# A change to a kernel

A Trainium2 kernel in raw Bass. Each change is traced through the code before it is run; then its result is given, and at the end why.

## The inputs

From the reference program:

~~~python
D_MODEL = 1024
BATCH = 1
SEQ = 512
DEPTH = 2
N_MIXERS = 2
CHUNK = 64
RMS_EPS = 1e-6
RWKV_HEAD = 64
RWKV_HEADS = D_MODEL // RWKV_HEAD
DECAY_LORA = max(32, int(round(1.8 * D_MODEL ** 0.5 / 32)) * 32)
A_LORA = max(32, int(round(1.8 * D_MODEL ** 0.5 / 32)) * 32)
GATE_LORA = max(32, int(round(0.6 * D_MODEL ** 0.8 / 32)) * 32)
GN_EPS = 64e-5
N_SHIFT_MIX = 6
SGU_BLOCK = 128
D_SGU = D_MODEL
SGU_GROUPS = 8
SGU_GROUP_DIM = D_SGU // SGU_GROUPS
LN_EPS = 1e-5
D_FF = -(-8 * D_MODEL // (3 * 256)) * 256
N_A = (DEPTH + 1) // N_MIXERS + (0 if N_MIXERS == 2 else 0)
N_B = DEPTH // N_MIXERS
DEPTH_2 = 1
D_MIX = D_MODEL
MLA_HEADS = 4
MLA_NOPE = 128
MLA_ROPE = 64
MLA_QK = MLA_NOPE + MLA_ROPE
MLA_V = 128
MLA_Q_LORA = 384
MLA_KV_LORA = 256
DIFF_HEADS = 4
DIFF_DQK = 64
DIFF_DV = 2 * DIFF_DQK
IN_MLA = MLA_Q_LORA + MLA_KV_LORA + MLA_ROPE
IN_DIFF_Q = DIFF_HEADS * 2 * DIFF_DQK
IN_DIFF_V = DIFF_HEADS * DIFF_DV
IN_COLS = IN_MLA + 2 * IN_DIFF_Q + IN_DIFF_V
def setup_inputs(seed=0):
    out = dict(first_inputs(seed))
    for name, value in second_inputs(seed + 1).items():
        if name != "x":
            out[name + "_2"] = value
    return out
def setup_inputs(seed=0):
    import zlib
    import numpy as np
    out = dict(_drawn_inputs(seed))
    spreads = {}
    factors = {'rwkv_w1': 2.992,
     'rwkv_w2': 2.965,
     'rwkv_gn_b': 2.947,
     'sgu_b_in': 4.106,
     'sgu_ln_b': 7.747,
     'ada_b_2': 8.0,
     'norm1_g_2': 8.0,
     'mla_q_lat_g_2': 8.0,
     'mla_w_q_up_2': 8.0,
     'mla_kv_lat_g_2': 8.0,
     'mla_w_kv_up_2': 5.291,
     'mla_q_g_2': 8.0,
     'mla_k_g_2': 8.0,
     'diff_q_g_2': 8.0,
     'diff_k_g_2': 8.0,
     'diff_lq1_2': 64.0,
     'diff_lk1_2': 64.0,
     'diff_lq2_2': 8.0,
     'diff_lk2_2': 8.0,
     'diff_subln_g_2': 8.0,
     'norm2_g_2': 8.0,
     'peer_w_q_2': 5.805,
     'peer_sub_keys_2': 5.794,
     'peer_u_2': 6.44,
     'peer_v_2': 5.791}
    for name, (base, spread) in spreads.items():
        noise = np.random.default_rng([zlib.crc32(name.encode()), seed]).standard_normal(out[name].shape)
        drawn = base * np.exp(spread * noise) if base else spread * noise
        out[name] = __import__('jax').numpy.asarray(drawn.astype(out[name].dtype))
    for name, factor in factors.items():
        out[name] = (out[name] * factor).astype(out[name].dtype)
    return out
~~~

## The kernel

This version passes the check below. Parts that the changes do not touch are left out, as marked.

~~~python
from contextlib import ExitStack
import numpy as np
import concourse.bass as bass
from concourse import mybir
F32 = mybir.dt.float32
R32 = mybir.dt.float32r
U8 = mybir.dt.uint8
U32 = mybir.dt.uint32
ALU = mybir.AluOpType
ACT = mybir.ActivationFunctionType
AX = mybir.AxisListType
T = 512
D = 1024
# ... lines 14 to 17 left out
AT_X, AT_RAW, AT_SPLIT, AT_PHASE, AT_CONST = 0, 16, 32, 56, 194
AHEAD = 2
NJ = 128
# ... lines 21 to 27 left out
class Events:
# ... lines 29 to 35 left out
    def up(self, name, *key, by=1):
        self.count[name] = self.values[(name, *key)] = self.count.get(name, 0) + by
        return self.sem(name), by
    def at(self, name, *key):
        if self.table is None:
            return None, 1
        name, *key = self.also.get((name, *key), (name, *key))
        return self.sem(name), self.table[(name, *key)]
    def same(self, event, other):
        self.also[event] = other
# ... lines 46 to 50 left out
    def wait_ge(self, sem, value):
        if self.met.get(id(sem), 0) < value:
            self.eng.wait_ge(sem, value)
            self.met[id(sem)] = value
# ... lines 55 to 62 left out
        self.n, self.by, self.left = 0, {}, [()] * len(self.aps)
# ... lines 64 to 66 left out
        before, self.left[i], self.by[key] = self.left[i], left, i
# ... lines 68 to 73 left out
    def plan(self, name, W, n_rows, n0, n1, split=True):
# ... lines 75 to 89 left out
def program(nc, I, out, ctx):
    ev = Events(lambda name: ctx.enter_context(nc.semaphore(name)))
    up, at = ev.up, ev.at
    def place(name, kb, shape, dt=F32):
        return nc.alloc_sbuf_tensor_at(name, shape, dt, offset=BASE + kb * KB)
    views = {}
    def f(name, kb, cols):
        if (name, kb, cols) not in views:
            views[name, kb, cols] = place(f"{name}_{kb}_{cols}", AT_PHASE + kb, [128, cols])
        return views[name, kb, cols][:, :]
# ... lines 100 to 110 left out
    banks = Banks([ctx.enter_context(nc.psum_tensor(f"bank{i}", [128, 512], F32))[:, :] for i in range(8)])
# ... lines 112 to 122 left out
    gb0 = sb("gb0", [128, D])[:, :]
# ... lines 124 to 163 left out
    N_PIECES = len(st.pieces)
# ... lines 165 to 181 left out
    def fetcher(sp, on_sp):
        done = [0]
        def fetch(upto):
            while done[0] < min(upto, N_PIECES):
# ... lines 186 to 191 left out
                sp.dma_start(raw_of(c), src).then_inc(*up(f"w in {c % 4}", c, by=16))
        return fetch
    def caster(act, on_act):
        done = [0]
        def cast(upto):
            while done[0] < min(upto, N_PIECES):
# ... lines 198 to 202 left out
                if split_at[c] >= 3:
                    on_act.wait_ge(*at("w used", split_order[split_at[c] - 3]))
                act.copy(parts_of(c)[0], raw_of(c)).then_inc(*up("w rounded", c))
        return cast
    def subtracter(dve, on_dve):
        done = [0]
        def rest(upto):
            while done[0] < min(upto, N_PIECES):
# ... lines 211 to 214 left out
                on_dve.wait_ge(*at("w rounded", c))
# ... lines 216 to 218 left out
    def tiles_of(kind, groups):
        got = []
        for gi, (g0, gw, _) in enumerate(groups):
            if kind == "F":
                got.append([(gi, q, g0 - groups[0][0] + j, min(128, gw - j)) for q, j in enumerate(range(0, gw, 128))])
# ... lines 224 to 226 left out
    def pe_gemm(pe, on_pe, kind, plan, operand, ready, emptied, beside=None):
# ... lines 228 to 230 left out
        for gi, (g0, gw, group) in enumerate(groups):
            tiles = tiles_of(kind, groups)[gi]
            got = [banks.take((plan, gi, q), *emptied(gi, q)) for _, q, _, _ in tiles]
            for c in group:
# ... lines 235 to 241 left out
                for (_, q, j, m), (b, before) in zip(tiles, got):
                    for k in range(k0, k0 + kn):
# ... lines 244 to 249 left out
                        for n, (a, y) in enumerate(three):
# ... lines 251 to 259 left out
                if c == group[-1]:
                    ev.same(("w used", c), ("tile full", plan, gi, tiles[-1][1]))
                else:
                    t.then_inc(*up("w used", c))
# ... lines 264 to 266 left out
    def evac_gemm(kind, plan, ahead, take, beside=None):
        groups = st.plans[plan]
        at_piece = 0
        for gi, (_, _, group) in enumerate(groups):
# ... lines 271 to 277 left out
    def last_piece(plan, k=None, group=-1):
        group = st.plans[plan][group][2]
        for c in group:
            if k is not None and st.pieces[c][3] <= k < st.pieces[c][3] + st.pieces[c][4]:
                return ("w used", c)
        return ("w used", group[-1])
    def normed(b, tt):
        return ("rows normed dve" if tt % 2 else "rows normed act", b, tt)
    def act_rows(act, on_act, b, rows, x_ready, rows_free=()):
        add = 2 if 1 <= b <= 4 else 0
        for s in range(4 + add + 3):
            for tt in range(min(3, s), -1, -1):
# ... lines 290 to 307 left out
                elif step == 2 and tt % 2 == 0:
                    on_act.wait_ge(*at("row rstd", b, tt))
                    act.activation(rows[:, tt, :], X[:, tt, :], ACT.Copy,
                                   scale=c).then_inc(*up("rows normed act", b, tt))
    def dve_rows(dve, on_dve, b, rows, o=None, half_done=None, x_free=()):
        add = 2 if 1 <= b <= 4 else 0
# ... lines 314 to 353 left out
    def act_parts(act, on_act, b, dst, gain, shifted=None, dst_free=()):
        for ft in range(KD):
            for what in dst_free:
                on_act.wait_ge(*at(*what))
            if shifted is None:
                on_act.wait_ge(*at("bank full", "rows", b, ft))
                act.activation(dst[0][:, ft, :], banks["rows", b, ft], ACT.Copy,
                               scale=gain(ft)).then_inc(*up("x rounded", "norm", b, ft))
            else:
                on_act.wait_ge(*at("norm shifted", b, ft))
                act.copy(dst[0][:, ft, :], shifted[ft % 2]).then_inc(*up("x rounded", "norm", b, ft))
    def dve_parts(dve, on_dve, b, dst, gain, shift=None, shifted=None):
        for ft in range(KD + 1):
            if shift is None and ft < KD:
                on_dve.wait_ge(*at("x rounded", "norm", b, ft))
# ... lines 369 to 377 left out
            if shift is not None and ft:
                on_dve.wait_ge(*at("x rounded", "norm", b, ft - 1))
# ... lines 380 to 392 left out
    def dve_post(dve, on_dve, b, plan, o, o_free):
        def take(gi, q, n0, n):
            for what in o_free:
                on_dve.wait_ge(*at(*what))
            on_dve.wait_ge(*at("gb0 in", b))
            on_dve.wait_ge(*at("post squares", b, gi, q))
            dve.tensor_tensor(o[:, q, n0:n0 + n], banks[plan, gi, q], gb0[:, n0:n0 + n],
# ... lines 400 to 409 left out
    lo_mid = [gb0[:, 0:512], gb0[:, 512:1024]]
# ... lines 411 to 417 left out
    MID = {"w1": ACT.Tanh, "a1": ACT.Copy, "g1": ACT.Sigmoid}
# ... lines 419 to 471 left out
    def act_decays(act, on_act, k):
# ... lines 473 to 479 left out
        act.activation(pt_[1], pt_[1], ACT.Exp, scale=-1.0).then_inc(*up("decays act", k, 1))
        act.activation(pt_[2], lw[:, k, :], ACT.Exp).then_inc(*up("decays act", k, 2))
        act.activation(se[:, k, :], se[:, k, :], ACT.Exp).then_inc(*up("decays act", k, 3))
    def dve_decays(dve, on_dve, n):
# ... lines 484 to 519 left out
        dve.tensor_tensor(p4, p4, sv[:, k].unsqueeze(2).to_broadcast([128, 4, 128]),
                          ALU.subtract).then_inc(*did("centred"))
        on_dve.wait_ge(*have("centred"))
        dve.tensor_tensor(lw[:, k, :], pt_[1], lw[:, k, :], ALU.subtract).then_inc(*did("before"))
# ... lines 524 to 558 left out
    def act_mix(act, on_act, i):
        for k in range(KD):
# ... lines 561 to 563 left out
            act.copy(xs[0][:, k, :], mt[k % 2]).then_inc(*up("x rounded", "mix", i, k))
    def act_project(act, on_act, cast):
        act_rows(act, on_act, 0, rows0, lambda tt: [(f"x in {tt}",)])
        on_act.wait_ge(*at("constants in"))
        for ft in range(0, KD, 2):
            on_act.wait_ge(*at("bank full", "rows", 0, ft))
            act.activation(h[:, ft, :], banks["rows", 0, ft], ACT.Copy, scale=vec("ng00", ft)).then_inc(*up("h", ft))
        for i in PROJ_ORDER:
            plan = PROJ[i]
            act_mix(act, on_act, i)
            def take(gi, q, n0, n):
                j = 4 * gi + q
                if j % 2 == 0:
                    on_act.wait_ge(*at("tile full", plan, gi, q))
                    if plan == "v":
                        on_act.wait_ge(*at("mix", 2, KD - 1))
                        act.copy(v_[:, q, n0:n0 + n], banks[plan, gi, q]).then_inc(*up("copied act", plan, j))
                    else:
                        act.copy((k_ if plan == "k" else r_)[:, j, :],
# ... lines 583 to 606 left out
        def take_g2(gi, q, n0, n):
            if q % 2 == 0:
                on_act.wait_ge(*at("tile full", "g2", gi, q))
                on_act.wait_ge(*at("decays dve", KD - 1, "all"))
                act.copy(gg[:, 4 * gi + q, :], banks["g2", gi, q]).then_inc(*up("copied act", "g2", 4 * gi + q))
        evac_gemm("F", "g2", cast, take_g2)
    def dve_mix(dve, on_dve, i):
# ... lines 614 to 622 left out
        for k in range(KD):
            if k + 1 < KD:
                mix(k + 1)
            on_dve.wait_ge(*at("x rounded", "mix", i, k))
# ... lines 627 to 685 left out
    first_set = [{n: f(f"{n}{q}", kb + 2 * i, 512).rearrange("p (h x) -> p h x", h=4) for i, n in enumerate(NAMES)}
                 for q, kb in enumerate((32, 48))]
# ... lines 688 to 696 left out
    id4 = ident.unsqueeze(1).to_broadcast([128, 4, 128])
    DECAYED = [("decays dve", KD - 1, "all"), ("decays act", KD - 1, 3)]
    def mk(i, n=4):
        return masks[:, i, :].unsqueeze(1).to_broadcast([128, n, 128])
    def chunk(g):
        return slice(g // 2 * 128, (g // 2 + 1) * 128)
    def pairs(g):
# ... lines 704 to 712 left out
    def pe_scan(pe, on_pe):
        for what in DECAYED:
            on_pe.wait_ge(*at(*what))
        def grid(g, name, q):
# ... lines 717 to 721 left out
            for i, pf in enumerate(pairs(g)):
# ... lines 723 to 735 left out
        def total(ga):
# ... lines 737 to 739 left out
            on_pe.wait_ge(*at("ada used", st.plans["ada", ga][0][2][3]))
# ... lines 741 to 747 left out
        for g in range(NG):
# ... lines 749 to 759 left out
            for li in range(1, 7):
                for u, (q, hv) in enumerate(UNITS):
# ... lines 762 to 770 left out
                for u, (q, hv) in enumerate(UNITS):
# ... lines 772 to 792 left out
            for i, pf in enumerate(pairs(g)):
# ... lines 794 to 812 left out
            for i, pf in enumerate(pairs(g)):
# ... lines 814 to 824 left out
            for i, pf in enumerate(pairs(g)):
# ... lines 826 to 837 left out
            if ch < 3:
# ... lines 839 to 843 left out
                for i, pf in enumerate(pairs(g)):
# ... lines 845 to 852 left out
            else:
                ev.same(("state full", g), ("y full", g))
    def act_scan(act, on_act):
# ... lines 856 to 859 left out
        def eye(g):
            for q in range(2):
                if g:
                    on_act.wait_ge(*at(*levels_end(g - 1)))
                act.copy(sets[g][q]["XT"], id4).then_inc(*up("xt eye", g, q))
        def turned(g, li, u):
            q, hv = UNITS[u]
            on_act.wait_ge(*at("turn full", g, li, u))
            act.copy(sets[g][q]["XT" if li else "X"][:, 2 * hv:2 * hv + 2, :],
# ... lines 869 to 878 left out
        for g in range(NG):
            ch, gp = divmod(g, 2)
            if gp == 0:
                for name, dst in (("b", bkT[ch % 2][0]), ("k", bkT[ch % 2][1])):
# ... lines 883 to 885 left out
                    act.copy(dst[:, 0:512], banks["bk", name, ch, 0]).then_inc(*up("bk", name, ch, 0))
            for li in range(1, 7):
                for u, (q, hv) in enumerate(UNITS):
                    on_act.wait_ge(*at("w full", g, li, u))
                    act.copy(sets[g][q]["W"][:, 2 * hv:2 * hv + 2, :],
# ... lines 891 to 898 left out
            act.copy(Gs, banks["g", g]).then_inc(*up("g copied", g))
# ... lines 900 to 904 left out
            act.copy(U, banks["u", g]).then_inc(*up("u copied", g))
# ... lines 906 to 911 left out
            act.copy(Yc, banks["y", g]).then_inc(*up("y copied", g))
        squares(NG - 1)
    def dve_scan(dve, on_dve):
# ... lines 915 to 938 left out
        def ada(n):
# ... lines 940 to 942 left out
            for k in range(2):
# ... lines 944 to 948 left out
                else:
                    on_dve.wait_ge(*at("dve step", "ada", ga, 2 * i + k - 1) if k else at("ada used", c - 1))
                    t = dve.scalar_tensor_tensor(acc, raw_of(c)[:, k, :], x, acc, ALU.mult, ALU.add)
                t.then_inc(*(up("ada used", c) if k else up("dve step", "ada", ga, 2 * i)))
# ... lines 953 to 966 left out
        def centre(g):
# ... lines 968 to 972 left out
            dve.tensor_tensor(c8, c8, mu.unsqueeze(2).to_broadcast([128, 8, 64]),
                              ALU.subtract).then_inc(*step(g, "centred"))
        def scale(g):
# ... lines 976 to 982 left out
            dve.tensor_tensor(c8, c8, va.unsqueeze(2).to_broadcast([128, 8, 64]),
                              ALU.mult).then_inc(*step(g, "scaled"))
        first(0)
        for g in range(NG):
            ch, gp = divmod(g, 2)
            if gp == 0:
                for name, dst in (("b", bkT[ch % 2][0]), ("k", bkT[ch % 2][1])):
# ... lines 990 to 993 left out
                    ev.same(("bk", name, ch, 1), ("bk dve", name, ch))
            for li in range(1, 7):
                for u, (q, hv) in enumerate(UNITS):
# ... lines 997 to 1002 left out
                if li == 4 and g:
                    centre(g - 1)
                    scale(g - 1)
# ... lines 1006 to 1008 left out
            if ch < 3:
                bb = banks["s", g].rearrange("p (h x) -> p h x", h=4)
                on_dve.wait_ge(*at("state full", g))
                for q in range(2):
                    pr = slice(64 * q, 64 * q + 64)
                    t = dve.tensor_tensor(ST[pr, 4 * gp:4 * gp + 4, pr], bb[pr, :, pr],
                                          se[pr, 4 * gp:4 * gp + 4, ch].unsqueeze(2).to_broadcast([64, 4, 64]),
# ... lines 1016 to 1018 left out
        scale(NG - 1)
        dve_gn(dve, on_dve, up, "v normed dve", NG - 1, "dve step")
    def dve_gn(eng, on, up_, done, g, chain):
# ... lines 1022 to 1027 left out
        eng.tensor_tensor(v8, v8, bonus[:, ch, 8 * gp:8 * gp + 8].unsqueeze(2).to_broadcast([128, 8, 64]), ALU.mult)
        on.wait_ge(*at("dve step", "y", g, "scaled"))
        on.wait_ge(*at("gn in"))
        eng.tensor_tensor(Yc, Yc, gb0[:, gc], ALU.mult).then_inc(*up_(chain, "gn", g, 0))
# ... lines 1032 to 1035 left out
    def pool_scan(pool, on_pool):
        for g in range(NG - 1):
            dve_gn(pool, on_pool, up, "v normed pool", g, "pool step")
# ... lines 1039 to 1053 left out
    def act_gated(act, on_act, cast):
        on_act.wait_ge(*at("y full", NG - 1))
        cast(st.plans["wo"][0][2][0] + AHEAD)
        for ft in range(KD):
            on_act.wait_ge(*at("gated", ft))
            act.copy(yF[0][:, ft, :], gy[ft % 2]).then_inc(*up("x rounded", "gated", ft))
        evac_gemm("T", "wo", cast, act_post(act, on_act, 1, "wo", junk0, [("bank full", "gated", KD - 1)]))
    def dve_gated(dve, on_dve, rest):
        on_dve.wait_ge(*at("y full", NG - 1))
        rest(st.plans["wo"][0][2][0] + AHEAD)
        for ft in range(KD + 1):
# ... lines 1065 to 1070 left out
            if ft:
                on_dve.wait_ge(*at("x rounded", "gated", ft - 1))
# ... lines 1073 to 1091 left out
    def act_ffn(act, on_act, i, cast):
# ... lines 1093 to 1096 left out
        for g in range(6):
# ... lines 1098 to 1106 left out
            def prod(gi, q, n0, n):
                j = 4 * g + q
                on_act.wait_ge(*at("ffn prod", i, j))
                act.copy(a2[0][:, j, :], ffn_tmp[j % 8]).then_inc(*up("x rounded", "ffn", i, j))
# ... lines 1111 to 1114 left out
    def dve_ffn(dve, on_dve, i, rest, o_prev, x_free=()):
        b, hh, a2 = FFN_B[i], ffn_h[i], ffn_a[i]
        dve_rows(dve, on_dve, b, ffn_rows, o_prev, x_free=x_free)
        rest(st.plans["gate", i, 0][0][2][0] + AHEAD)
        dve_parts(dve, on_dve, b, hh, lambda ft: vec(f"ng{i}2", ft))
        def split(j):
            on_dve.wait_ge(*at("x rounded", "ffn", i, j))
# ... lines 1122 to 1126 left out
                on_dve.wait_ge(*at("tile full", ("up", i, g), gi, q))
                on_dve.wait_ge(*at("gate silu", i, j))
                dve.tensor_tensor(ffn_tmp[j % 8], ffn_tmp[j % 8], banks[("up", i, g), gi, q],
                                  ALU.mult).then_inc(*up("ffn prod", i, j))
# ... lines 1131 to 1147 left out
    def sp_sgu(sp, on_sp):
        on_sp.wait_ge(*at("x added", 2, 3))
        sp.dma_start(bb0, I["sgu_b_in"][0, D:2 * D].partition_broadcast(128)).then_inc(*up("sgu in", by=16))
        sp.dma_start(wsn.rearrange("p (g j) -> p g j", g=8),
                     I["sgu_ws"][0].rearrange("g i j -> i g j")).then_inc(*up("sgu in", by=16))
        sp.dma_start(bsr, I["sgu_bs"][0].rearrange("(o g) i -> o (g i)", o=1)).then_inc(*up("sgu in", by=16))
        sp.dma_start(gb0, I["sgu_ln_w"][0].partition_broadcast(128)).then_inc(*up("sgu in", by=16))
        on_sp.wait_ge(*at("v normed dve", NG - 1))
        sp.dma_start(gb1, I["sgu_ln_b"][0].partition_broadcast(128)).then_inc(*up("sgu in", by=16))
# ... lines 1157 to 1190 left out
    def act_sgu(act, on_act, cast):
# ... lines 1192 to 1194 left out
        def take_v(gi, q, n0, n):
            on_act.wait_ge(*at("sgu biased", gi, q))
            act.activation(sgu_v[:, q, n0:n0 + n], btmp[q % 2], ACT.Gelu).then_inc(*up("sgu v", gi, q))
# ... lines 1198 to 1201 left out
        def take_u(gi, q, n0, n):
            on_act.wait_ge(*at("tile full", "sgu u", gi, q))
            act.activation(sgu_u[:, 4 * gi + q, :], banks["sgu u", gi, q], ACT.Gelu,
# ... lines 1205 to 1208 left out
        for g in range(8):
            on_act.wait_ge(*at("sgu gated", g))
            act.copy(sgu_us[0][:, g, :], sgu_u[:, g, :]).then_inc(*up("x rounded", "sgu", g))
        evac_gemm("T", "sgu out", cast,
                  act_post(act, on_act, 3, "sgu out", junk0, [("tile full", "sgu u", 1, 3)]))
    def dve_sgu(dve, on_dve, rest):
# ... lines 1215 to 1265 left out
        def split(g):
            on_dve.wait_ge(*at("x rounded", "sgu", g))
# ... lines 1268 to 1278 left out
    def pool_sgu(pool, on_pool):
        on_pool.wait_ge(*at("sgu in"))
        for tt in range(NT):
            on_pool.wait_ge(*at("sgu rows", tt))
            pool.tensor_tensor(sgu_v[:, tt, :], sgu_v[:, tt, :], gb0, ALU.mult).then_inc(*up("pool step", "sgu", tt))
            on_pool.wait_ge(*at("pool step", "sgu", tt))
# ... lines 1285 to 1304 left out
    ptm = [f("p", 83, 512), f("p", 85, 512), f("p", 28, 512), f("p", 30, 512), gb0[:, 0:512], gb0[:, 512:1024]]
# ... lines 1306 to 1330 left out
    def bc(v, n, m):
        return v.unsqueeze(2).to_broadcast([128, n, m])
    def rope(eng, on, x, n, tt, r, gain, tmp, chain, key):
        c1 = cosr[:, tt].unsqueeze(1).to_broadcast([128, n, 32])
        s1 = sinr[:, tt].unsqueeze(1).to_broadcast([128, n, 32])
# ... lines 1336 to 1340 left out
        eng.tensor_tensor(x, x, gain.unsqueeze(1).to_broadcast([128, n, 64]),
# ... lines 1342 to 1377 left out
        first, half = {("in", 1): (0, 0), ("in", 3): (0, 1), "q up": (2, 1)}[plan]
# ... lines 1379 to 1382 left out
    def sp_attn(sp, on_sp):
        on_sp.wait_ge(*at("x added", 4, 3))
        for dst, src in ((cosr, I["k_cos"].rearrange("(t p) n -> p t n", p=128)),
# ... lines 1386 to 1394 left out
            sp.dma_start(dst, src).then_inc(*up("attn in", by=16))
    def sp_mask(sp, on_sp):
        on_sp.wait_ge(*at("tile full", "kv up", 1, 3))
        sp.dma_start(negm, I["k_negm"]).then_inc(*up("negm in", by=16))
    def pe_gate_rows(pe, on_pe, b_, col, ready):
        on_pe.wait_ge(*at(*ready))
        for hf in range(2):
# ... lines 1402 to 1404 left out
            for i in range(4):
                k = hf * 4 + i
                t = pe.matmul(b[:, i * 128:(i + 1) * 128], mod[:, col + k:col + k + 1].to_broadcast([128, 128]),
# ... lines 1408 to 1414 left out
    def pe_turn(pe, on_pe, key, sources, full, *left):
        b, before = banks.take(key, *left)
        for what in before:
            on_pe.wait_ge(*at(*what))
        for i, x in enumerate(sources):
            t = pe.transpose(b[0:x.shape[1], i * 128:(i + 1) * 128], x, ident)
        t.then_inc(*up(*full))
    def pe_attn(pe, on_pe):
# ... lines 1423 to 1453 left out
        for step in range(36):
            if step == 15:
                turn_mla()
            for u, phase in phases(step):
                qt, hh = AT_UNITS[u]
                n = (qt + 1) * 128
                if phase == "soft":
# ... lines 1461 to 1470 left out
                    for i, two_ in zip(soft_ids(u), terms):
# ... lines 1472 to 1474 left out
                        for x, (l_, r__) in enumerate(two_):
# ... lines 1476 to 1508 left out
    def copier(mine, copy, on, plan, dst):
        def take(gi, q, n0, n):
            if q % 2 == mine:
                on.wait_ge(*at("tile full", plan, gi, q))
                copy(dst[:, q, n0:n0 + n], banks[plan, gi, q][:, 0:n]).then_inc(*up(*copied(plan, 4 * gi + q)))
# ... lines 1514 to 1524 left out
    def act_attn(act, on_act, cast):
# ... lines 1526 to 1528 left out
        for i in range(4):
            evac_gemm("T", ("in", i), cast, copier(0, act.copy, on_act, ("in", i), pj[:, :, IN_AT[i]:2240]),
# ... lines 1531 to 1542 left out
        for ft in range(5):
            on_act.wait_ge(*at("bank full", "lat", ft))
            act.activation(lat2[0][:, ft, :], banks["lat", ft], ACT.Copy,
                           scale=vec("qlat", ft) if ft < 3 else vec("kvlat", ft - 3)).then_inc(
                               *up("x rounded", "lat", ft))
        evac_gemm("T", "q up", cast, copier(0, act.copy, on_act, "q up", qt_),
                  rope_beside(act_rope_diff, act, on_act, "q up"))
        evac_gemm("T", "kv up", cast, copier(0, act.copy, on_act, "kv up", kv))
        on_act.wait_ge(*at("dve step", "lam", "sums"))
        act.activation(ls[:, 0:2], ls[:, 0:2], ACT.Exp).then_inc(*up("lam exp"))
        for ft in range(0, 8, 2):
            on_act.wait_ge(*at("bank full", "dqk", ft))
            act.copy(dqk[:, ft, :], banks["dqk", ft]).then_inc(*up("copied act", "dqk", ft))
# ... lines 1556 to 1566 left out
        for step in range(36):
# ... lines 1568 to 1572 left out
            if step == 15:
                for n in range(0, 13, 2):
# ... lines 1575 to 1577 left out
                    if n < 8:
                        act.activation(d, b, ACT.Copy, scale=vec("qg" if n < 4 else "kg", 0)).then_inc(
                            *up("copied act", "mla", n))
                    else:
                        act.copy(d, b).then_inc(*up("copied act", "mla", n))
            for u, phase in phases(step):
                qt, hh = AT_UNITS[u]
                n = (qt + 1) * 128
                if phase == "soft":
                    for i in soft_ids(u):
# ... lines 1588 to 1590 left out
                        act.activation(ptm[i % 6][:, 0:n], banks["soft", i][:, 0:n], ACT.Exp, bias=scol(i, 1),
                                       scale=64 ** -0.5 if u < 16 else 192 ** -0.5,
                                       accum_out=scol(i, 2)).then_inc(*up("att exp", i))
                elif phase == "turn" and u % 2 == 0:
# ... lines 1595 to 1597 left out
                    act.copy(ptt[u % 3][:, 0:n], banks["p turn", u][:, 0:n]).then_inc(*up("copied act", "p turn", u))
# ... lines 1599 to 1607 left out
        for ft in range(8):
            on_act.wait_ge(*at("bank full", "attno", ft))
            act.activation(mF[0][:, ft, :], banks["attno", ft], ACT.Copy,
                           scale=vec("subln", 0) if ft >= 4 else 1.0).then_inc(*up("x rounded", "attno", ft))
# ... lines 1612 to 1614 left out
    def dve_attn(dve, on_dve, rest):
# ... lines 1616 to 1619 left out
        for i in range(4):
            evac_gemm("T", ("in", i), rest, copier(1, dve.tensor_copy, on_dve, ("in", i), pj[:, :, IN_AT[i]:2240]),
                      rope_beside(dve_rope_diff, dve, on_dve, ("in", i)) if i % 2 else None)
            if i == 1:
# ... lines 1624 to 1630 left out
                for tt in range(NT):
                    for n, cs in enumerate((slice(0, 384), slice(384, 640))):
# ... lines 1633 to 1635 left out
        for ft in range(5):
            on_dve.wait_ge(*at("x rounded", "lat", ft))
# ... lines 1638 to 1743 left out
        for ft in range(8):
            on_dve.wait_ge(*at("x rounded", "attno", ft))
# ... lines 1746 to 1748 left out
        dve_gate_rows(dve, on_dve, 5, gb0)
        def take_x(gi, q, n0, n):
            on_dve.wait_ge(*at("tile full", "attn out", gi, q))
            on_dve.wait_ge(*at("gate rows", 5, 1))
            dve.tensor_tensor(at_tmp[:, q, n0:n0 + n], banks["attn out", gi, q], gb0[:, n0:n0 + n],
# ... lines 1754 to 1758 left out
    def pool_attn(pool, on_pool):
        on_pool.wait_ge(*at("dve step", "mla", "rstd"))
        for tt in range(NT):
# ... lines 1762 to 1764 left out
            rope(pool, on_pool, q4[:, :, 128:192], 4, tt, rs[:, tt, 4:8], gm, wm[:, 1536:2048], "pool step",
                 ("rope", tt, 0))
            rope(pool, on_pool, kp, 1, tt, rs[:, tt, 12:13], gmk, wm[:, 2048:2560], "pool step", ("rope", tt, 1))
# ... lines 1768 to 1777 left out
    tv, ti, tif = piece(256), piece(256), piece(256)
    fv, fp = piece(128), piece(128)
    fa, fb = piece(128), piece(128)
    gt_, ii, jj = piece(128), piece(128), piece(128)
    sw, mz = piece(128), piece(16)
    cand = f("cand", 64, 2048)
# ... lines 1784 to 1798 stand in the diff
    Gb = [f("gd", 76 + 16 * q, 4096) for q in range(2)]
    gl = [f("gl", 108 + 2 * q, 512) for q in range(5)]
    Cb = [[place(f"coef{n}{q}", AT_PHASE + 118 + 4 * q + 2 * h, [128, 512], R32)[:, :] for h, n in enumerate("hl")]
# ... lines 1802 to 1823 stand in the diff
        on_pe.wait_ge(*at("u split", j))
        for k in range(KD):
            for i, (un, hn) in enumerate(((0, 0), (0, 1), (1, 0))):
                t = pe.matmul(b, tb[un][:, k * 128:(k + 1) * 128], peer_h[hn][:, k, :], start=k == 0 and i == 0,
                              stop=k == 7 and i == 2)
# ... lines 1829 to 1840 stand in the diff
        def __call__(self, n=1):
            for _ in range(n):
                self.one(self.j)
                self.j += 1
        def until(self, j):
            self(j - self.j)
    def sp_units(sp, on_sp):
        def one(j):
            if j + 2 < NJ:
                sp_u(sp, on_sp, j + 2)
        return Units(one)
    def pe_units(pe, on_pe):
# ... lines 1853 to 1860 stand in the diff
        on_sp.wait_ge(*at("x gated", 1, 3))
        sp.dma_start(pkn, I["peer_sub_keys_2"][0].rearrange("h s n d -> n (h s) d")).then_inc(*up("keys in", by=16))
        sp.dma_start(iot, I["k_iota"].partition_broadcast(128)).then_inc(*up("iota in", by=16))
        sp_u(sp, on_sp, 0)
        sp_u(sp, on_sp, 1)
        for tt in range(NT):
            units(16)
            for part in range(4):
                units(2)
                on_sp.wait_ge(*at("staged", tt, part, 28))
                sp.dma_start(Gd[tt * 4 + part], stage[part % 2].rearrange("p j t -> p (j t)")).then_inc(
                    *up(f"coefs out {part % 2}", tt, part, by=16))
    def pe_route(pe, on_pe, units):
# ... lines 1874 to 1882 left out
        for tt in range(NT):
# ... lines 1884 to 1892 left out
                                  start=True, stop=True)
                t.then_inc(*up("bank full", "scores", tt, g))
            units(16)
            on_pe.wait_ge(*at("dve step", "route", tt, "weights"))
            pe_turn(pe, on_pe, ("ijg", tt), (ii, jj, gt_), ("bank full", "ijg", tt), ("ijg", tt))
            for part in range(4):
                for q in range(0, 32, 4):
# ... lines 1900 to 1912 stand in the diff
        act_rows(act, on_act, 5, peer_rows, lambda tt: [("x gated", 1, tt)])
        cast(st.plans["peer q"][0][2][0] + AHEAD)
        act_parts(act, on_act, 5, peer_h, None, shifted)
        def take_q(gi, q, n0, n):
            if q % 2 == 0:
                on_act.wait_ge(*at("tile full", "peer q", gi, q))
                act.copy(qF[:, 4 * gi + q, :], banks["peer q", gi, q]).then_inc(*up("copied act", "peer q", 4 * gi + q))
        evac_gemm("F", "peer q", cast, take_q)
        for g in range(0, 4, 2):
            on_act.wait_ge(*at("bank full", "pkT", g))
# ... lines 1923 to 1928 stand in the diff
                if tt:
                    on_act.wait_ge(*at("top", tt - 1, "s", 12, 4, 3))
                act.copy(sc[:, g * 4:g * 4 + 4, :], banks["scores", tt, g].rearrange("p (a b) -> p a b", a=4)).then_inc(
                    *up("scores", tt, g))
# ... lines 1933 to 1941 stand in the diff
                    act.copy(stage[part % 2][:, :, q:q + 4].rearrange("p j t -> p t j"),
                             banks["g", tt, part, q].rearrange("p (t j) -> p t j", t=4)).then_inc(
                                 *up("staged", tt, part, q))
                    if q % 16 == 12:
                        units()
    def dve_route(dve, on_dve, rest):
        dve_rows(dve, on_dve, 5, peer_rows)
# ... lines 1949 to 1962 left out
        def top16(rows, *key):
            for step in range(5):
                for i, (x, v, at_) in enumerate(rows):
# ... lines 1966 to 1983 left out
        for tt in range(NT):
# ... lines 1985 to 1993 left out
            dve.tensor_copy(tif, ti.bitcast(U32)).then_inc(*did("places"))
            for h0 in (0, 4):
                group = []
                for h_ in range(h0, h0 + 4):
                    ch = cand[:, h_ * 256:(h_ + 1) * 256]
                    t = dve.tensor_tensor(ch.rearrange("p (a b) -> p a b", a=16),
                                          s4[:, h_, 0, :].unsqueeze(2).to_broadcast([128, 16, 16]),
                                          s4[:, h_, 1, :].unsqueeze(1).to_broadcast([128, 16, 16]), ALU.add)
# ... lines 2002 to 2013 left out
            for src, half, dst in ((fa, 0, ii), (fb, 1, jj)):
                s3 = src.rearrange("p (h k) -> p h k", h=8)
                c3 = [cand[:, h_ * 256:(h_ + 1) * 256].rearrange("p (k a) -> p k a", k=16) for h_ in range(8)]
                for h_ in range(8):
                    dve.tensor_tensor(c3[h_], s3[:, h_, :].unsqueeze(2).to_broadcast([128, 16, 16]),
                                      iob.unsqueeze(1).to_broadcast([128, 16, 16]),
                                      ALU.is_equal).then_inc(*did(("equal", half, h_)))
                for h_ in range(8):
                    on_dve.wait_ge(*have(("equal", half, h_)))
                    t = dve.tensor_tensor(c3[h_], c3[h_], f4[:, h_, half, :].unsqueeze(1).to_broadcast([128, 16, 16]),
# ... lines 2024 to 2029 left out
            dve.tensor_tensor(sw3, fv3, fv3[:, :, 0:1].to_broadcast([128, 8, 16]),
                              ALU.subtract).then_inc(*did("less top"))
            on_dve.wait_ge(*at("route exp", tt))
            dve.tensor_reduce(mz[:, 0:8], sw3, AX.X, ALU.add).then_inc(*did("sum"))
            on_dve.wait_ge(*have("sum"))
            dve.reciprocal(mz[:, 0:8], mz[:, 0:8]).then_inc(*did("one over"))
            on_dve.wait_ge(*have("one over"))
            dve.tensor_tensor(g3, sw3, mz[:, 0:8].unsqueeze(2).to_broadcast([128, 8, 16]),
                              ALU.mult).then_inc(*did("weights"))
# ... lines 2039 to 2056 stand in the diff
            if j % 8 == 0:
                if j >= 16:
                    on_sp.wait_ge(*at("coef prod", j - 9))
                sp.dma_start(Gb[j // 8 % 2].rearrange("p (h x) -> p h x", h=16),
                             Gd.rearrange("h i x -> i h x")[:, :, 32 * j:32 * j + 256]).then_inc(
                                 *up(f"coefs in {j // 8 % 2}", j // 8, by=16))
# ... lines 2063 to 2069 stand in the diff
        units.until(NJ - V_AHEAD)
        for what in ROUTED:
            on_sp.wait_ge(*at(*what))
        for j in range(V_AHEAD - 1):
            load(j)
            units()
        units.until(NJ)
        for j in range(V_AHEAD - 1, NJ):
            load(j)
    def pe_experts(pe, on_pe, units):
        units.until(NJ)
        ys = {}
        for tt in range(NT):
            for n in range(2):
                ys[tt, n] = banks.take(("y", tt, n))
        def add(j, tt, n, last):
# ... lines 2086 to 2091 left out
            for i, (cn, vn) in enumerate(((0, 0), (0, 1), (1, 0))):
# ... lines 2093 to 2095 left out
        for j in range(NJ - 2):
# ... lines 2097 to 2100 left out
        for tt in range(NT):
            for n in range(2):
                add(NJ - 2, tt, n, False)
                add(NJ - 1, tt, n, True).then_inc(*up("y full", tt, n))
    def act_experts(act, on_act, units):
        def parts(j):
# ... lines 2107 to 2109 left out
            else:
                for what in ROUTED:
                    on_act.wait_ge(*at(*what))
            act.copy(Vs[j % 4][0], Vb[j % 3]).then_inc(*up("v rounded", j))
            on_act.wait_ge(*at("coef prod", j))
            act.copy(Cb[j % 4][0], gl[j % 5]).then_inc(*up("coef rounded", j))
        units.until(NJ - V_AHEAD + 1)
# ... lines 2117 to 2119 left out
        for j in range(V_AHEAD - 1, NJ):
            parts(j)
    def dve_experts(dve, on_dve):
        def prod(j):
            a = gl[j % 5].rearrange("p (h t) -> p h t", h=16)
            on_dve.wait_ge(*at(f"acts in {j % 5}", j))
            on_dve.wait_ge(*at(f"coefs in {j // 8 % 2}", j // 8))
# ... lines 2127 to 2129 left out
        for j in range(NJ):
            if j + 1 < NJ:
                prod(j + 1)
            on_dve.wait_ge(*at("coef rounded", j))
# ... lines 2134 to 2136 left out
        for tt in range(NT):
# ... lines 2138 to 2141 left out
                    on_dve.wait_ge(*at("x done", tt - 1, n))
                dve.tensor_tensor(y_tmp[n], banks["y", tt, n], gb1[:, ns], ALU.mult).then_inc(*up("y gated", tt, n))
                on_dve.wait_ge(*at("y gated", tt, n))
                dve.tensor_tensor(X[:, tt, ns], X[:, tt, ns], y_tmp[n], ALU.add).then_inc(*up("x done", tt, n))
    def pool_experts(pool, on_pool):
        def v_rest(j):
            on_pool.wait_ge(*at("v rounded", j))
# ... lines 2149 to 2157 stand in the diff
        for j in range(V_AHEAD, NJ):
            v_rest(j)
    def gain(sp, on_sp, b, vector, *free):
        for what in free:
            on_sp.wait_ge(*at(*what))
        sp.dma_start(gb0, vector.partition_broadcast(128)).then_inc(*up("gb0 in", b, by=16))
    def sp_program(sp):
        on_sp = Waits(sp)
        fetch = fetcher(sp, on_sp)
        for tt in range(NT):
            sp.dma_start(X[:, tt, :], I["x"][0, tt * 128:(tt + 1) * 128, :]).then_inc(*up(f"x in {tt}", by=16))
        for dst, src in ((ident, "k_ident"), (vec1, "k_vec1"), (vec2, "k_vec2"), (bones, "k_bones")):
            sp.dma_start(dst, I[src]).then_inc(*up("constants in", by=16))
        sp.dma_start(masks.rearrange("p a b -> p (a b)"), I["k_masks"]).then_inc(*up("constants in", by=16))
        fetch(st.plans["ada", 0][0][2][0])
        on_sp.wait_ge(*at("tile full", "g2", 1, 3))
        sp.dma_start(gb0, I["rwkv_gn_w"][0].partition_broadcast(128)).then_inc(
            *up("gn in", by=16))
        sp.dma_start(gb1, I["rwkv_gn_b"][0].partition_broadcast(128)).then_inc(
            *up("gn in", by=16))
        fetch(st.plans["wo"][0][2][0] + 4)
        on_sp.wait_ge(*at("v normed dve", NG - 1))
        sp.dma_start(X, I["x"][0].rearrange("(t p) d -> p t d", p=128)).then_inc(*up("x again", by=16))
# ... lines 2181 to 2195 left out
        fetch(N_PIECES)
        sp_route(sp, on_sp, units)
        sp_experts(sp, on_sp, units)
        for tt in range(NT):
            on_sp.wait_ge(*at("x done", tt, 1))
            sp.dma_start(out[0, tt * 128:(tt + 1) * 128, :], X[:, tt, :]).then_inc(*up("stored", by=16))
        on_sp.wait_ge(*at("stored"))
    def pe_program(pe):
        on_pe = Waits(pe)
# ... lines 2205 to 2217 left out
        on_act = Waits(act)
# ... lines 2219 to 2230 left out
        on_dve = Waits(dve)
# ... lines 2232 to 2241 left out
    def pool_program(pool):
        on_pool = Waits(pool)
        pool_scan(pool, on_pool)
        pool_sgu(pool, on_pool)
        pool_attn(pool, on_pool)
        pool_experts(pool, on_pool)
# ... lines 2248 to 2250 left out
    ev.counted()
# ... lines 2252 to 2267 left out
def constants(inputs):
# ... lines 2269 to 2271 left out
    for n, m in enumerate(LEVELS):
# ... lines 2273 to 2306 left out
def kernel(**inputs):
# ... lines 2308 to 2312 left out
    u = np.asarray(inputs["peer_u_2"])[0].reshape(128, 128, KD, 128)
    laid["peer_u_2"] = u.transpose(1, 3, 2, 0).reshape(128, 128, D)
# ... lines 2315 to 2323 left out
~~~

## The check

Each version is built for the chip and then run in the instruction-level simulator with its race detector on. The run must end, and the outputs must be finite and agree with the reference within bounds. A version can fail by a data race, a semaphore race, a deadlock, NaN or inf, wrong values, a read of memory that it has not written, or a refusal by the build. The simulator fills memory that was never written with NaN and refuses most reads of bytes that still belong to an earlier tile.

## Change 1, to the kernel above

~~~diff
--- before.py
+++ after.py
@@ -1784,15 +1784,15 @@
     iot, iob = gb0[:, 0:128], gb0[:, 0:16]
     trs = [gb0[:, 144 + i * 128:272 + i * 128] for i in range(3)]
     stage = [f("stage", 96 + 16 * i, 4096).rearrange("p (j t) -> p j t", j=128) for i in range(2)]
-    onehots = [f("oh", 128 + i, 256) for i in range(10)] + [gb0[:, 528:784]]
-    onehots += [place(f"onehot{i}", AT_SPLIT + 20 + i, [128, 256])[:, :] for i in range(4)]
+    onehots = [[x[:, 512 * h:512 * h + 512].rearrange("p (t n) -> p t n", t=4) for h in range(2)]
+               for x in (f("oh", 128, 1024), f("oh", 132, 1024), place("onehot2", AT_RAW + 36, [128, 1024])[:, :])]
     Gd = nc.dram_tensor("coefs", [16, 128, 128 * 32], F32, kind="Internal").ap()
     Ad = nc.dram_tensor("acts", [NJ, 128, T], F32, kind="Internal").ap()
     Vd = I["peer_v_2"][0].rearrange("(i j) d -> i j d", j=128)
-    Eu = [place(f"eu{q}", AT_RAW + 4 * q, [128, 1024])[:, :] for q in range(3)]
-    Et = [[place(f"et{n}{q}", AT_RAW + 12 + 8 * q + 4 * h, [128, 1024], R32)[:, :] for h, n in enumerate("hl")]
-          for q in range(2)]
-    Eg = [place(f"eg{q}", AT_RAW + 28 + 2 * q, [128, 512])[:, :] for q in range(4)]
+    Eu = [place(f"eu{q}", AT_RAW + 4 * q, [128, 1024])[:, :] for q in range(2)]
+    Et = [[place(f"et{n}{q}", AT_RAW + 8 + 8 * q + 4 * h, [128, 1024], R32)[:, :] for h, n in enumerate("hl")]
+          for q in range(3)]
+    Eg = [place(f"eg{q}", AT_RAW + 32 + 2 * q, [128, 512])[:, :] for q in range(2)]
     Vb = [f("vb", 32 + 4 * q, 1024) for q in range(3)]
     Vs = [[place(f"vs{n}{q}", AT_PHASE + 44 + 8 * q + 4 * h, [128, 1024], R32)[:, :] for h, n in enumerate("hl")]
           for q in range(4)]
@@ -1802,22 +1802,24 @@
           for q in range(4)]
     y_tmp = [f("y", 134, 512), f("y", 136, 512)]
     def sp_u(sp, on_sp, j):
-        if j < 3:
+        if j < 2:
             on_sp.wait_ge(*at("w split", max(c for c in range(N_PIECES) if c % 4 == j)))
         else:
-            on_sp.wait_ge(*at("u split", j - 3))
-        sp.dma_start(Eu[j % 3], I["peer_u_2"][j]).then_inc(*up(f"u in {j % 3}", j, by=16))
+            on_sp.wait_ge(*at("u split", j - 2))
+        sp.dma_start(Eu[j % 2], I["peer_u_2"][j]).then_inc(*up(f"u in {j % 2}", j, by=16))
     def act_u(act, on_act, j):
-        on_act.wait_ge(*at(f"u in {j % 3}", j))
-        if j >= 2:
-            on_act.wait_ge(*at("act full", j - 2))
-        act.copy(Et[j % 2][0], Eu[j % 3]).then_inc(*up("u rounded", j))
+        on_act.wait_ge(*at(f"u in {j % 2}", j))
+        if j >= 3:
+            on_act.wait_ge(*at("act full", j - 3))
+        else:
+            on_act.wait_ge(*at("w split", N_PIECES - 1))
+        act.copy(Et[j % 3][0], Eu[j % 2]).then_inc(*up("u rounded", j))
     def pool_u(pool, on_pool, j):
         on_pool.wait_ge(*at("u rounded", j))
-        pool.tensor_tensor(Et[j % 2][1], Eu[j % 3], Et[j % 2][0].bitcast(F32),
+        pool.tensor_tensor(Et[j % 3][1], Eu[j % 2], Et[j % 3][0].bitcast(F32),
                            ALU.subtract).then_inc(*up("u split", j))
     def pe_activate(pe, on_pe, j):
-        tb = Et[j % 2]
+        tb = Et[j % 3]
         b, before = banks.take(("act", j), ("gelu", j))
         for what in before:
             on_pe.wait_ge(*at(*what))
@@ -1829,12 +1831,12 @@
         t.then_inc(*up("act full", j))
     def act_gelu(act, on_act, j):
         on_act.wait_ge(*at("act full", j))
-        if j >= 4:
-            on_act.wait_ge(*at(f"act out {j % 4}", j - 4))
-        act.activation(Eg[j % 4], banks["act", j], ACT.Gelu).then_inc(*up("gelu", j))
+        if j >= 2:
+            on_act.wait_ge(*at(f"act out {j % 2}", j - 2))
+        act.activation(Eg[j % 2], banks["act", j], ACT.Gelu).then_inc(*up("gelu", j))
     def pool_store(pool, on_pool, j):
         on_pool.wait_ge(*at("gelu", j))
-        pool.dma_start(Ad[j], Eg[j % 4]).then_inc(*up(f"act out {j % 4}", j, by=16))
+        pool.dma_start(Ad[j], Eg[j % 2]).then_inc(*up(f"act out {j % 2}", j, by=16))
     class Units:
         def __init__(self, one):
             self.one, self.j = one, 0
@@ -1853,8 +1855,8 @@
         return Units(lambda j: pe_activate(pe, on_pe, j))
     def act_units(act, on_act):
         def one(j):
-            if j + 1 < NJ:
-                act_u(act, on_act, j + 1)
+            if j + 2 < NJ:
+                act_u(act, on_act, j + 2)
             act_gelu(act, on_act, j)
         return Units(one)
     def sp_route(sp, on_sp, units):
@@ -1900,13 +1902,12 @@
                     b, before = banks.take(("g", tt, part, q), ("staged", tt, part, q))
                     for what in before:
                         on_pe.wait_ge(*at(*what))
+                    oi, oj = onehots[n % 3]
+                    on_pe.wait_ge(*at("onehot", n))
                     for x in range(4):
-                        oi, oj = onehots[n % 15][:, 0:128], onehots[n % 15][:, 128:256]
-                        on_pe.wait_ge(*at("onehot", n))
-                        pe.matmul(b[:, x * 128:(x + 1) * 128], oi, oj, start=True,
-                                  stop=True).then_inc(*up("onehot used", n))
-                        n += 1
-                    ev.same(("g full", tt, part, q), ("onehot used", n - 1))
+                        t = pe.matmul(b[:, x * 128:(x + 1) * 128], oi[:, x, :], oj[:, x, :], start=True, stop=True)
+                    t.then_inc(*up("pairs full", n))
+                    n += 1
                     if q % 16 == 12:
                         units()
     def act_route(act, on_act, cast, units):
@@ -1923,6 +1924,14 @@
             act.copy(kT[:, g * 4:g * 4 + 4, :], banks["pkT", g].rearrange("p (a b) -> p a b", a=4)).then_inc(
                 *up("copied act", "pkT", g))
         act_u(act, on_act, 0)
+        act_u(act, on_act, 1)
+        def weigh(m):
+            on_act.wait_ge(*at("places", m))
+            for x in range(4):
+                c = m % 32 * 4 + x
+                oj = onehots[m % 3][1][:, x, :]
+                t = act.activation(oj, oj, ACT.Copy, scale=trs[2][:, c:c + 1])
+            t.then_inc(*up("onehot", m))
         for tt in range(NT):
             for g in range(4):
                 on_act.wait_ge(*at("bank full", "scores", tt, g))
@@ -1933,9 +1942,13 @@
             units(16)
             on_act.wait_ge(*at("dve step", "route", tt, "less top"))
             act.activation(sw, sw, ACT.Exp).then_inc(*up("route exp", tt))
+            weigh(32 * tt)
             for part in range(4):
                 for q in range(0, 32, 4):
-                    on_act.wait_ge(*at("g full", tt, part, q))
+                    m = 32 * tt + 8 * part + q // 4
+                    if m % 32 != 31:
+                        weigh(m + 1)
+                    on_act.wait_ge(*at("pairs full", m))
                     n = 4 * tt + part
                     if n >= 2:
                         on_act.wait_ge(*at(f"coefs out {part % 2}", (n - 2) // 4, (n - 2) % 4))
@@ -2039,18 +2052,16 @@
             on_dve.wait_ge(*at("bank full", "ijg", tt))
             dve.tensor_copy(gb0[:, 144:528], banks["ijg", tt][:, 0:384]).then_inc(*up("ijg", tt))
             on_dve.wait_ge(*at("ijg", tt))
-            for part in range(4):
-                for q in range(0, 32, 4):
-                    for x in range(4):
-                        c = part * 32 + q + x
-                        oi, oj = onehots[n % 15][:, 0:128], onehots[n % 15][:, 128:256]
-                        if n >= 15:
-                            on_dve.wait_ge(*at("onehot used", n - 15))
-                        dve.tensor_scalar(oi, iot, trs[0][:, c:c + 1], 0.0, ALU.is_equal, ALU.add)
-                        dve.tensor_scalar(oj, iot, trs[1][:, c:c + 1], trs[2][:, c:c + 1], ALU.is_equal,
-                                          ALU.mult).then_inc(*up("onehot", n))
-                        n += 1
-    ROUTED = [("onehot used", 511), ("staged", 3, 3, 28), ("coefs out 0", 3, 2), ("coefs out 1", 3, 3)]
+            for m in range(32):
+                if n >= 3:
+                    on_dve.wait_ge(*at("pairs full", n - 3))
+                for half in range(2):
+                    t = dve.tensor_tensor(onehots[n % 3][half], iot.unsqueeze(1).to_broadcast([128, 4, 128]),
+                                          trs[half][:, 4 * m:4 * m + 4].unsqueeze(2).to_broadcast([128, 4, 128]),
+                                          ALU.is_equal)
+                t.then_inc(*up("places", n))
+                n += 1
+    ROUTED = [("pairs full", 127), ("staged", 3, 3, 28), ("coefs out 0", 3, 2), ("coefs out 1", 3, 3)]
     V_AHEAD = 4
     def sp_experts(sp, on_sp, units):
         def load(j):
@@ -2063,7 +2074,7 @@
             if j >= 3:
                 on_sp.wait_ge(*at("v split", j - 3))
             sp.dma_start(Vb[j % 3], Vd[:, j, :]).then_inc(*up(f"v in {j % 3}", j, by=16))
-            on_sp.wait_ge(*at(f"act out {j % 4}", j))
+            on_sp.wait_ge(*at(f"act out {j % 2}", j))
             if j >= 5:
                 on_sp.wait_ge(*at("coef split", j - 5))
             sp.dma_start(gl[j % 5], Ad[j]).then_inc(*up(f"acts in {j % 5}", j, by=16))
@@ -2149,9 +2160,10 @@
             pool.tensor_tensor(Vs[j % 4][1], Vb[j % 3], Vs[j % 4][0].bitcast(F32),
                                ALU.subtract).then_inc(*up("v split", j))
         pool_u(pool, on_pool, 0)
+        pool_u(pool, on_pool, 1)
         for j in range(NJ):
-            if j + 1 < NJ:
-                pool_u(pool, on_pool, j + 1)
+            if j + 2 < NJ:
+                pool_u(pool, on_pool, j + 2)
             pool_store(pool, on_pool, j)
             if j >= NJ - V_AHEAD:
                 v_rest(j - NJ + V_AHEAD)
~~~

### Trace

1. The hunks in order.
- Layout: `onehots` becomes three pairs of [128, 4, 128] halves. `Eu` has 2 slots, `Et` 3, `Eg` 2, the last two at new offsets.
- `sp_u`, `act_u`, `pool_u`, `pe_activate`: the moduli follow, and `act_u` gains a wait on `("w split", N_PIECES - 1)` for j < 3.
- `act_gelu`, `pool_store`: semaphore `act out` goes modulo 2.
- `act_units`: looks ahead by two.
- `pe_route`: one wait and one increment `pairs full` per four matmuls.
- `act_route`: adds `act_u(1)` and `weigh`, and waits on `pairs full`.
- `dve_route`: two `tensor_tensor` per four tokens, increment `places`. `ROUTED` uses `("pairs full", 127)`.
- `sp_experts`: `act out {j % 2}`.
- `pool_experts`: looks ahead by two.

2. Do the new places collide? With AT_RAW = 16, in KB: `Eu` 16–24, `Et` 24–32, 32–40, 40–48, `Eg` 48–52, `onehot2` 52–56. AT_PHASE is 56, so the last buffer ends exactly there. `oh` takes 56+128 to 56+136, inside the old 128–138 and before AT_CONST at 194 (phase offset 138). `stage` ends at phase offset 128. No new buffer overlaps another live one of the routing phase. `y_tmp` at 134 and coef at 118–134 share bytes with `oh`, as taken up in step 9.

3. Do the first writes meet older users? `Eu[0]` and `Eu[1]` are raw slots 0 and 1. `sp_u` waits for the highest piece with c % 4 == j. `Et[0]` at 24–32 is raw slots 2 and 3, whose readers are the caster on ACT itself and the subtracter on DVE. `on_act.wait_ge(*at("w split", N_PIECES - 1))` covers the DVE reads, since DVE runs its queue in order. `Et[1]` and `Et[2]` lie on the split area that PE reads in "peer q".

4. Can PE still be reading split bytes when `act_u(1)` writes 32–36? ACT has waited for even tiles only, and tile 3 is last to read the last piece. But `act_u(1)` stands after `at("bank full", "pkT", g)` for g = 0 and 2. The Trainium skill (TensorE) states that matmuls complete in program order, so this closes if the key turns follow the gemm. Those PE lines (1874–1882) are left out. The passing version's Pool write of `Et[0][1]` already landed at 32–36 under the same predecessors, which makes that order consistent but does not show it for 36–40. `Et[2]` is written in ACT's unit 0, after four waits on "scores", whose matmuls need the finished `qF`. `Eg` at 48 comes later still, and `onehot2` after "ijg". The leftover is small.

5. Unit ring, trip j = 0: ACT does `act_u(2)` (needs `u in 0`, second count), from SP unit 0, `sp_u(2)`, which waits `u split 0`; Pool gives that from the initial `pool_u(0)`. Trip j = 16: `act_u(18)` waits `act full 15`, matching slot 18 % 3 = 15 % 3, and `u in 18` from SP unit 16, which waits `u split 16` after ACT's unit 14. The chain always goes down by two. Pool's `pool_u(j + 2)` then `pool_store(j)` matches ACT's `act_u(j + 2)` then gelu j. Pool's write of `Et[j % 3][1]` follows `u rounded`, so `act full j-3` is inherited. `Eu` is reused only after Pool, its last reader. No open hazard.

6. Does SP stall between parts? At tt = 0, part 0, SP issues units 16 and 17 (`u split 16`, `17`, from ACT units 14 and 15, inside `units(16)`), then waits `staged(0,0,28)`. ACT's unit 16 comes after m = 3 and needs SP unit 16, already issued. Its unit 17 comes after m = 7 staged. SP part 1: `sp_u(21)` waits `u split 19`, from ACT unit 17, which needs no later SP work. Part 2's staging waits `coefs out 0` of part 0, issued earlier. At tt = 1 SP's units 24–39 pair with ACT's 24–39. The chain has no cycle.

7. One-hot ring. DVE trip n = 0 writes pair 0 and increments `places`; n = 3 waits `pairs full 0`. ACT runs `weigh(0)`, then at m = 0 `weigh(1)`, then waits `pairs full 0`. At m = 6: `weigh(7)` needs `places 7`, which needs `pairs full 4`; PE reaches that after unit 16, which needs `u split 16`, already given, and banks released by `staged` or gelu work ACT has finished. PE's pair m needs `onehot m`, produced in ACT's trip m-1. At m = 31 the look-ahead is skipped, and the next `weigh(32)` comes after ACT's "less top" of the next tt. DVE's n = 32 waits `pairs full 29`, the last user of slot 2. The ring turns.

8. Are bytes and values right? `onehots[n % 3][half]` gets iota n equal to `trs[half][:, 4m + x]`; old c = 32·part + q + x equals 4m + x with m = 8·part + q/4. `weigh` takes c = m % 32 * 4 + x of `trs[2]`, the same column. One-hot times weight in fp32 by a Copy is exact like the old multiply. Broadcast inputs of DVE lie in SBUF at partition 0; ACT's `scale` as a [128,1] operand is legal by the ScalarE page. PE reads `oi` written by DVE: ordered through `places`, then `onehot`. Only the last of four ACT instructions increments; the Trainium skill (PSUM page) calls the ScalarE queue strict FIFO, and the last follows the others. `trs` is overwritten for tt+1 only after "ijg" from PE, which had waited for `onehot 32tt+31`, so after ACT's last read of `trs[2]`.

9. Expert phase. `ROUTED` has `pairs full` 127 = 4·32 − 1, the last. The coefficient buffers on ACT wait on it before touching `oh`; `y_tmp` comes after PE's "y full". `act out {j % 2}`: store j is issued only after gelu j, which waited for store j-2, so one DMA per semaphore is in flight, and the SP value for j is unambiguous.

10. The tail, where look-ahead meets V loads: ACT unit 124 now needs `u in 126`, from SP unit 124, which stands after `load(0)`. `load(0)` waits ROUTED and `act out` 0, both independent of unit 124. ACT unit 125 needs SP unit 125, after `load(1)`, whose Vb slot 1 is free. SP's `load(3)` waits `v split 0`: Pool at j = 124 does `pool_u(126)`, store 124, `v_rest(0)`, which needs ACT's `v rounded 0`. ACT lines 2117–2119 are left out; either order of parts and units there finds its sources earlier. Gelu 127 waits `act out` of 125, after `v_rest(0)`, available likewise. No cycle appears.

11. Nothing printed leads to a fault. The riskiest new access is `act_u(1)` and Pool's lo write on 32–40 while the gemm may still read; it rests on the "pkT" wait and PE order. The next riskiest is ACT's in-place weighting, closed by `on_pe.wait_ge(*at("onehot", n))` and `pairs full`. The forecast is a pass, with a data race the main alternative.

Verdict before the run: it passes the check (chance of passing: 83 in 100).

### Result

The version passed the check. It also gave the right result on a Trainium2 chip.

## Why change 1 passed

A near version deadlocked:

~~~text
DeadlockException: Deadlock detected!
simulate(): machine quiescent with 17 timeline(s) still parked — deadlock:
  core 0 I-1499: parked on SemWait { wait: SyncWait { sync_type: semaphore, id: 133, ant_name: Some("s_33_g_copied"), wait_mode: sem_ge_imm, wait_value: Some(1), wait_reg: None }, receive_overhead_ns: 12 }
  core 0 I-18475: parked on SemWait { wait: SyncWait { sync_type: semaphore, id: 107, ant_name: Some("s_7_g_full"), wait_mode: sem_ge_imm, wait_value: Some(9), wait_reg: None }, receive_overhead_ns: 8 }
[cut]
~~~

From that version to this one:

~~~diff
--- before.py
+++ after.py
@@ -1907,5 +1907,5 @@
                     for x in range(4):
                         t = pe.matmul(b[:, x * 128:(x + 1) * 128], oi[:, x, :], oj[:, x, :], start=True, stop=True)
-                    t.then_inc(*up("g full", n))
+                    t.then_inc(*up("pairs full", n))
                     n += 1
                     if q % 16 == 12:
@@ -1949,5 +1949,5 @@
                     if m % 32 != 31:
                         weigh(m + 1)
-                    on_act.wait_ge(*at("g full", m))
+                    on_act.wait_ge(*at("pairs full", m))
                     n = 4 * tt + part
                     if n >= 2:
@@ -2055,5 +2055,5 @@
             for m in range(32):
                 if n >= 3:
-                    on_dve.wait_ge(*at("g full", n - 3))
+                    on_dve.wait_ge(*at("pairs full", n - 3))
                 for half in range(2):
                     t = dve.tensor_tensor(onehots[n % 3][half], iot.unsqueeze(1).to_broadcast([128, 4, 128]),
@@ -2062,5 +2062,5 @@
                 t.then_inc(*up("places", n))
                 n += 1
-    ROUTED = [("g full", 127), ("staged", 3, 3, 28), ("coefs out 0", 3, 2), ("coefs out 1", 3, 3)]
+    ROUTED = [("pairs full", 127), ("staged", 3, 3, 28), ("coefs out 0", 3, 2), ("coefs out 1", 3, 3)]
     V_AHEAD = 4
     def sp_experts(sp, on_sp, units):
~~~

The place most easily broken is the name of the new per-group event, and `t.then_inc(*up("pairs full", n))` keeps it right. In the code's `up`, the count belongs to the name alone, and the value is stored under name and key: `self.values[(name, *key)] = ...`. `at` reads one value for each key. A second increment under an old name and key therefore replaces the value that earlier waits use.

The near version wrote `up("g full", n)` with n from 0. The scan already uses `"g full"` per group; its wait and increment lines are left out, but `act.copy(Gs, banks["g", g])` points there. With four chunks of two groups, NG is 8. The scan would use up counts 1 to 8, so routing's n = 0 stores 9 under `("g full", 0)`.

The message fits: one instruction is parked on `s_7_g_full` at 9, another on `s_33_g_copied` at 1. Likely ACT waits for routing's increment before the first G copy, while PE waits for that copy and never reaches routing. The kernel before the change used `("g full", tt, part, q)`, a longer key aliased by `ev.same`, so it could not collide. The deciding rule is in the code. The simulator and the chip both passed the renamed version.

The trace in hindsight. The forecast was right, but no step asked whether a new event name was already in use, the fault of the near version. Step 1 only lists `pairs full`; step 7 follows its ring and assumes that each wait gets its own value.



Step 4 rests on left-out PE lines. Step 7's "banks released by `staged` or gelu work ACT has finished" rests on the left-out Banks code. Step 10's "either order of parts and units there finds its sources earlier" is a guess about left-out ACT lines: it holds if they alternate, while running all units first would stop gelu 127.

The pass settles steps 4, 7 and 10 in the simulator; the chip run gave the right result.

To carry over. When a change adds an increment in a kernel whose events are looked up by name and key, check that no earlier part increments the same name with the same key, because the later value replaces the earlier wait's value.
